# A change to a kernel

A Trainium2 kernel in raw Bass. Each change is traced through the code before it is run; then its result is given, and at the end why.

## The inputs

From the reference program:

~~~python
D_MODEL = 2048
BATCH = 1
SEQ = 512
DEPTH = 1
DEC_BATCH = 8
DEC_SEQ = 8
PAST_LEN = 4096
PAGE_SIZE = 128
MIX_WIDTH = D_MODEL
LRU_WIDTH = MIX_WIDTH // 2
LRU_HEADS = 8
LRU_BLOCK = LRU_WIDTH // LRU_HEADS
LRU_C = 8.0
CONV_W = 4
DN_WIDTH = MIX_WIDTH - LRU_WIDTH
DN_HEADS = 8
DN_DK = 128
DN_DV = DN_WIDTH // DN_HEADS
DN_KEY = DN_HEADS * DN_DK
DN_CONV_CH = 2 * DN_KEY + DN_WIDTH
DN_CHUNK = 64
IN_COLS = 2 * LRU_WIDTH + DN_CONV_CH + DN_WIDTH + 2 * DN_HEADS
PEER_HEADS = 8
PEER_NKEYS = 128
PEER_N_EXPERTS = PEER_NKEYS * PEER_NKEYS
PEER_QDIM = 256
PEER_HALF = PEER_QDIM // 2
PEER_TOPK = 16
PEER_BLOCK = 128
NORM_EPS = 1e-6
kernel_name = 'hymba_rglru_gdn_peer_adaln_step'
~~~

The reference program's inputs, by name, type and shape:

~~~text
x_prompt: float32 [1, 512, 2048]
x_sample: float32 [8, 8, 2048]
state_lru_conv: float32 [1, 8, 3, 1024]
state_lru_h: float32 [1, 8, 1024]
state_dn_conv: float32 [1, 8, 3, 3072]
state_dn_S: float32 [1, 8, 8, 128, 128]
c_prompt: float32 [1, 2048]
c_sample: float32 [8, 2048]
w_ada: float32 [1, 2048, 12288]
b_ada: float32 [1, 12288]
norm_mix_w: float32 [1, 2048]
norm_ffn_w: float32 [1, 2048]
w_in: float32 [1, 2048, 6160]
lru_conv_w: float32 [1, 4, 1024]
lru_conv_b: float32 [1, 1024]
lru_wa: float32 [1, 8, 128, 128]
lru_ba: float32 [1, 1024]
lru_wx: float32 [1, 8, 128, 128]
lru_bx: float32 [1, 1024]
lru_lambda: float32 [1, 1024]
dn_conv_w: float32 [1, 4, 3072]
dn_A_log: float32 [1, 8]
dn_dt_bias: float32 [1, 8]
dn_norm_w: float32 [1, 128]
w_out: float32 [1, 2048, 2048]
peer_wq: float32 [1, 2048, 2048]
peer_subkeys: float32 [1, 8, 2, 128, 128]
peer_u: float32 [1, 16384, 2048]
peer_v: float32 [1, 16384, 2048]
final_norm_w: float32 [2048]
~~~

## The kernel

This version passes the check below. Parts that the changes do not touch are left out, as marked.

~~~python
from contextlib import ExitStack
import numpy as np
import concourse.bass as bass
from concourse import mybir
ALU = mybir.AluOpType
ACT = mybir.ActivationFunctionType
AX = mybir.AxisListType
F32 = mybir.dt.float32
F32R = mybir.dt.float32r
U32 = mybir.dt.uint32
P = 128
D = 2048
KT = D // P
# ... lines 14 to 17 left out
HT = T // 2
NC = 1 + NB
H = 8
# ... lines 21 to 31 left out
HALF = 8 * P
# ... lines 33 to 86 left out
class Nth:
    def __init__(self, c, i=0, per=0):
        self.c, self.i, self.per = c, i, per
        self.n = c + i * per
        self.slot = c % 4
        assert per % 4 == 0
    def plus(self, j):
        return Nth(self.c + j, self.i, self.per)
# ... lines 95 to 99 left out
def build(nc, a):
    stack = ExitStack()
    with stack:
# ... lines 103 to 120 left out
        raw_at = base[0]
        raw = sb("raw", [P, 2, HALF])
        whi = sb("whi", [P, 4, HALF], F32R)
# ... lines 124 to 131 left out
        after = base[0]
# ... lines 133 to 139 left out
        whole_halves = [(act_hi, act_lo, slice(th * HT, (th + 1) * HT)) for th in range(2)]
        parted = [(hi_s, lo_s, slice(0, SPT)), (hi_d, lo_d, slice(0, DT))]
        gps = ps("gps", [P, 4, NBANK])
# ... lines 143 to 149 left out
        W = Sems()
        W.loaded0, W.loaded1, W.hi, W.lo, W.used = sems(stack, "w_loaded0", "w_loaded1", "w_hi", "w_lo", "w_used")
        W.lo_dve, = sems(stack, "w_lo_dve")
        w_row = sems(stack, *(f"w_row{n}" for n in range(RING)))
        W.act_steps, W.dve_steps = sems(stack, "w_act_steps", "w_dve_steps")
        act_total, dve_total = [0], [0]
        W.loaded2, W.loaded3 = sems(stack, "w_loaded2", "w_loaded3")
        w_loaded = [W.loaded0, W.loaded1, W.loaded2, W.loaded3]
        raws = [raw[:, 0, :], raw[:, 1, :]]
        N_SHARED = 2 + 12 * H + 2 * KT + 4 * H + 18
        N_DEEP = N_SHARED - 2
        def by_dve(k):
            return k.c >= N_SHARED - 1 and k.slot == 3
        def lo_done(k):
            m = k.c - N_SHARED
            if by_dve(k):
                return W.lo_dve, m // 4 + 2 + k.i * (k.per // 4)
            if m < -4 or m < 0 and isinstance(k.n, int):
                return W.lo, k.n + 1
            return W.lo, N_SHARED + m // 4 * 3 + m % 4 + 1 + k.i * (k.per // 4 * 3)
        def deep(k):
            return k.c >= N_DEEP
        def raw_at(k):
            return (k.c - N_DEEP) % 4 if deep(k) else k.c % 2
        def raw_of(k):
            return raws[raw_at(k)]
        def loads(k):
            if not deep(k):
                return 16 * (k.c // 2 + 1) + k.i * (8 * k.per)
            before = N_DEEP // 2 if raw_at(k) < 2 else 0
            return 16 * (before + (k.c - N_DEEP) // 4 + 1) + k.i * (4 * k.per)
        def load_half(sp, src, k):
            if k.c >= N_DEEP + 2:
                sp.wait_ge(*lo_done(k.plus(-4)))
            elif not (isinstance(k.n, int) and k.n < 2):
                sp.wait_ge(*lo_done(k.plus(-2)))
            sp.dma_start(raw_of(k), src).then_inc(w_loaded[raw_at(k)], 16)
        def split_hi(act, k):
            act.wait_ge(w_loaded[raw_at(k)], loads(k))
            if not (isinstance(k.n, int) and k.n < 4):
                act.wait_ge(W.used, k.n - 3)
            act.copy(whi[:, k.slot, :], raw_of(k)).then_inc(W.hi, 1)
        def split_lo(pool, k):
            pool.wait_ge(W.hi, k.n + 1)
            pool.tensor_tensor(wlo[:, k.slot, :], raw_of(k), whi[:, k.slot, :].bitcast(F32),
                               ALU.subtract).then_inc(W.lo, 1)
        def split_lo_dve(dve, k):
            dve.wait_ge(W.hi, k.n + 1)
            dve.tensor_tensor(wlo[:, k.slot, :], raw_of(k), whi[:, k.slot, :].bitcast(F32),
                              ALU.subtract).then_inc(W.lo_dve, 1)
        def gemm_dense(pe, k, half, bank):
            pe.wait_ge(*lo_done(k))
            for kk in range(8):
                kt = half * 8 + kk
                hi, lo = (w[:, k.slot, kk * P:(kk + 1) * P] for w in (whi, wlo))
                for n, (w, x) in enumerate(((hi, hi_d), (hi, lo_d), (lo, hi_d))):
                    m = pe.matmul(gps[:, bank, 0:DT], w, x[:, kt, :],
                                  start=(kt == 0 and n == 0), stop=(kt == KT - 1 and n == 2))
            m.then_inc(W.used, 1)
        def gemm_part(pe, k, half, pair, first, count, ready=None, parts=whole_halves):
            if first == 0:
                pe.wait_ge(W.lo, k.n + 1)
            for kk in range(first, first + count):
                kt = half * 8 + kk
                if ready:
                    ready(pe, kt)
                hi, lo = (w[:, k.slot, kk * P:(kk + 1) * P] for w in (whi, wlo))
                for n, (w, part) in enumerate(((hi, 0), (hi, 1), (lo, 0))):
                    for th in range(2):
                        cols = parts[th][2]
                        m = pe.matmul(gps[:, 2 * pair + th, 0:cols.stop - cols.start], w, parts[th][part][:, kt, cols],
                                      start=(kt == 0 and n == 0), stop=(kt == KT - 1 and n == 2))
            if first + count == 8:
                m.then_inc(W.used, 1)
            return m
        def bc(ap, shape):
            return ap.broadcast_to(list(shape))
        def samples(ap):
            return ap[:, TP:T].rearrange("p (b s) -> p b s", b=NB)
        def padded(ap, first, count):
            return ap[:, SB0:SB0 + NB * SP].rearrange("p (b s) -> p b s", b=NB)[:, :, first:first + count]
        ctx0 = stack.enter_context(ExitStack())
        S = Sems()
        S.consts, S.x, S.c, S.silu, S.ones = sems(ctx0, "p0_consts", "p0_x", "p0_c", "p0_silu", "p0_ones")
        S.sq, S.sqpe, S.stat, S.cs_hi, S.cs_lo = sems(ctx0, "p0_sq", "p0_sqpe", "p0_stat", "p0_cs_hi", "p0_cs_lo")
        S.rows, S.tr, S.added, S.pair = sems(ctx0, "p0_rows", "p0_tr", "p0_added", "p0_pair")
        s_wada = sems(ctx0, "p0_wada0", "p0_wada1", "p0_wada2", "p0_wada3")
        S.hi, S.lo_dve, S.lo_pool, S.used = sems(ctx0, "p0_hi", "p0_lo_dve", "p0_lo_pool", "p0_used")
        at2 = [after]
        gcol = sb("gcol", [P, H, NTT], at=at2)
        sp16 = sb("sp16", [P, H], at=at2)
        p3at = at2[0]
        lam = sb("lam", [P, H], at=at2)
        headv = sb("headv", [P, 2], at=at2)
        big = [sb(f"big{n}", [P, T], at=at2) for n in range(6)]
        small = [sb(f"small{n}", [P, H], at=at2) for n in range(5)]
        rowT = sb("rowT", [P, 4, T], at=at2)
        at0 = [act_at]
        KQ = 4
        wada = sb("wada", [P, 4, KQ, NBANK], at=at0)
        wada_hi = sb("wada_hi", [P, 4, KQ, NBANK], F32R, at=at0)
        at0 = [at2[0]]
        xT = sb("xT", [P, KT, T], at=at0)
        rB = sb("rB", [P, T], at=at0)
        amod = sb("amod", [P, KT, NC], at=at0)
        tmp = sb("tmp", [P, 4, T], at=at0)
        arow = sb("arow", [P, 2, NBANK], at=at0)
        ct = sb("ct", [P, KT, NC], at=at0)
        cs = sb("cs", [P, KT, NC], at=at0)
        sq = sb("sq", [P, 2, T], at=at0)
        csr = sb("csr", [P, KT, 2 * NC], F32R, at=at0)
        pair = sb("pair", [P, NC], at=at0)
        wada_lo = [sb(f"wada_lo{n}", [P, KQ, NBANK], F32R, at=[at]) for n, at in enumerate(
            (p3at, p3at + KQ * NBANK * 4, act_at + 8 * KQ * NBANK * 4, wlo_at + 2 * HALF * 4))]
        NGA = 6 * D // NBANK
        ON_POOL = 1
        ON_DVE = (0, 2, 3)
        def wada_lo_done(g, q):
            if q == ON_POOL:
                return S.lo_pool, g + 1
            return S.lo_dve, g * 3 + (ON_DVE.index(q) + 1)
        with nc.Block() as block:
            @block.sync
            def _(sp):
                sp.dma_start(const[:, :], a["consts"]).then_inc(S.consts, 16)
                sp.dma_start(vecs[:, :], a["vecs"]).then_inc(S.consts, 16)
                sp.dma_start(ct[:, :, :], a["c_t"]).then_inc(S.c, 16)
# ... lines 277 to 285 left out
                for n in range(2):
                    load_half(sp, a["w_ba"][n], Nth(n))
            def wada_rest(eng, g, q, sem):
                eng.wait_ge(S.hi, g * 4 + (q + 1))
                eng.tensor_tensor(wada_lo[q][:, :, :], wada[:, q], wada_hi[:, q].bitcast(F32), ALU.subtract).then_inc(sem, 1)
            @block.gpsimd
            def _(pool):
# ... lines 293 to 295 left out
                for n in range(2):
                    split_lo(pool, Nth(n))
            @block.scalar
            def _(act):
# ... lines 300 to 309 left out
                def wada_rounded(g):
                    for q in range(4):
                        act.wait_ge(s_wada[q], g * 16 + 16)
                        if not (isinstance(g, int) and g == 0):
                            act.wait_ge(S.used, g * 4 + (q - 3))
                        act.copy(wada_hi[:, q], wada[:, q]).then_inc(S.hi, 1)
# ... lines 316 to 324 left out
                for n in range(2):
                    split_hi(act, Nth(n))
            @block.tensor
            def _(pe):
# ... lines 329 to 337 left out
                pe.wait_ge(S.pair, 1)
                def products(g, slot):
                    if not (isinstance(g, int) and g < 2):
                        pe.wait_ge(S.rows, g - 1)
                    for q in range(4):
                        pe.wait_ge(*wada_lo_done(g, q))
                        for kk in range(KQ):
                            k = q * KQ + kk
                            pe.matmul(gps[0:2 * NC, slot, :], csr[:, k, :], wada_hi[:, q, kk, :],
                                      start=(k == 0), stop=False)
                            m = pe.matmul(gps[0:2 * NC, slot, :], csr[:, k, :], wada_lo[q][:, kk, :],
                                          start=False, stop=(k == KT - 1))
                        m.then_inc(S.used, 1)
                def turn(g, slot):
# ... lines 352 to 354 left out
                    for c in range(4):
                        m = pe.matmul(gps[:, 2 + slot, c * NC:(c + 1) * NC], arow[0:2 * NC, slot, c * P:(c + 1) * P],
                                      pair[0:2 * NC, :], start=True, stop=True)
# ... lines 358 to 368 left out
            def _(dve):
# ... lines 370 to 372 left out
                dve.tensor_tensor(pair[0:2 * NC, :], ident[0:2 * NC, 0:NC], ident[0:2 * NC, NC:2 * NC],
                                  ALU.add).then_inc(S.pair, 1)
# ... lines 375 to 377 left out
                def copy_row(g, slot):
                    dve.wait_ge(S.used, g * 4 + 4)
                    if not (isinstance(g, int) and g < 2):
                        dve.wait_ge(S.tr, g - 1)
                    dve.tensor_copy(arow[0:2 * NC, slot, :], gps[0:2 * NC, slot, :]).then_inc(S.rows, 1)
                def add_bias(g, slot):
                    dve.wait_ge(S.tr, g + 1)
                    turned = gps[:, 2 + slot, 0:4 * NC].rearrange("p (c n) -> p c n", n=NC)
# ... lines 386 to 388 left out
                def group(g, slot):
                    wada_rest(dve, g, 0, S.lo_dve)
                    if not isinstance(g, int) or g >= 1:
                        copy_row(g - 1, 1 - slot)
                    wada_rest(dve, g, 2, S.lo_dve)
                    if not isinstance(g, int) or g >= 2:
                        add_bias(g - 2, slot)
# ... lines 396 to 406 left out
        M.h, M.hi, M.lo_dve, M.lo_pool = sems(stack, "mod_h", "mod_hi", "mod_lo_dve", "mod_lo_pool")
        M.scales, M.normed, M.prompt = sems(stack, "mod_scales", "mod_normed", "mod_prompt")
        def modulate(before, src, rstd, amod, tmp, weight, shift, scale, layout):
            per = len(layout)
            on_dve = [k for k in range(KT) if k % 3 != 0]
            def rest(eng, k, sem):
                for hi, lo, cols in layout:
                    eng.tensor_tensor(lo[:, k, :], tmp[:, k % 4, cols], hi[:, k, :].bitcast(F32),
# ... lines 415 to 419 left out
            def dve_part(dve):
# ... lines 421 to 425 left out
                for k in range(KT + 2):
# ... lines 427 to 436 left out
                    if k - 2 in on_dve:
                        dve.wait_ge(M.hi, before + per * (k - 1))
                        rest(dve, k - 2, M.lo_dve)
            def act_part(act):
                act.wait_ge(M.scales, before // KT + 1)
                for k in range(KT):
# ... lines 443 to 448 left out
                    for hi, lo, cols in layout:
                        act.copy(hi[:, k, :], t[:, cols]).then_inc(M.hi, 1)
            def pool_part(pool):
                for k in range(KT):
                    if k not in on_dve:
                        pool.wait_ge(M.hi, before + per * (k + 1))
# ... lines 455 to 459 left out
        with ExitStack() as c2:
# ... lines 461 to 466 left out
            with nc.Block() as block:
                @block.sync
                def _(sp):
                    sp.dma_start(lam[:, :], a["lam_t"]).then_inc(S.in_, 16)
                    sp.dma_start(headv[0:H, :], a["head_v"]).then_inc(S.in_, 16)
                    for n in range(2 * AHEAD + 2):
                        load_half(sp, a["w_in"][n], Nth(2 + n))
# ... lines 474 to 477 left out
                def _(pool):
                    first_h[2](pool)
                    for n in range(2 * AHEAD + 2):
                        split_lo(pool, Nth(2 + n))
                @block.tensor
                def _(pe):
                    for n in range(2):
                        m = gemm_part(pe, Nth(n), n, 1, 0, 8, first_h[3])
                    pe.matmul(dps[:, 3, 0:1], ones[:, :], ones[:, 0:1], start=True, stop=True).then_inc(S.mm, 1)
                    for tile in range(AHEAD):
# ... lines 488 to 490 left out
                        for half in range(2):
                            gemm_part(pe, Nth(2 + 2 * tile + half), half, tile, 0, 8)
# ... lines 493 to 499 left out
                def _(act):
# ... lines 501 to 503 left out
                    for n in range(2):
                        split_hi(act, Nth(2 + n))
# ... lines 506 to 513 left out
                    for n in (4, 5):
                        split_hi(act, Nth(n))
# ... lines 516 to 522 left out
                    for n in range(6, 2 * AHEAD + 4):
                        split_hi(act, Nth(n))
# ... lines 525 to 603 left out
        N4 = 2 + 12 * H
        MIXES = 5
        mixin = sb("mixin", [P, KT, T], at=[after - KT * T * 4])
        with ExitStack() as c3:
            S = Sems()
            S.mix, S.mixhi, S.mixlo, S.mixlast = sems(c3, "p3_mix", "p3_mixhi", "p3_mixlo", "p3_mixlast")
# ... lines 610 to 614 left out
            S.evq, S.evk, S.evv, S.evz, S.cvq = sems(c3, "p3_evq", "p3_evk", "p3_evv", "p3_evz", "p3_cvq")
            S.cvk, S.cvv, S.slq = sems(c3, "p3_cvk", "p3_cvv", "p3_slq")
            S.rowsl, S.sq, S.nrm, S.invn, S.prod = sems(c3, "p3_rowsl", "p3_sq", "p3_nrm", "p3_invn", "p3_prod")
            S.gram, S.mind, S.expd, S.ktk, S.uinit = sems(c3, "p3_gram", "p3_mind", "p3_expd", "p3_ktk", "p3_uinit")
            S.tini, S.tcop, S.lm, S.qlev, S.qcop = sems(c3, "p3_tini", "p3_tcop", "p3_lm", "p3_qlev", "p3_qcop")
            S.dlev, S.upd, S.xs, S.rts, S.rtt = sems(c3, "p3_dlev", "p3_upd", "p3_xs", "p3_rts", "p3_rtt")
            S.rcs, S.vsm, S.vms, S.ats, S.oss = sems(c3, "p3_rcs", "p3_vsm", "p3_vms", "p3_ats", "p3_oss")
            S.dss0, S.dss1, S.sup0, S.sup1, S.rp = sems(c3, "p3_dss0", "p3_dss1", "p3_sup0", "p3_sup1", "p3_rp")
            S.rcp, S.vp, S.vcp, S.op, S.sup = sems(c3, "p3_rcp", "p3_vp", "p3_vcp", "p3_op", "p3_sup")
            S.ocp, S.osq, S.onrm, S.oinv, S.oout = sems(c3, "p3_ocp", "p3_osq", "p3_onrm", "p3_oinv", "p3_oout")
            S.sload, S.stcl, S.o_out, S.st_out, S.sst_out = \
                sems(c3, "p3_sload", "p3_stcl", "p3_o_out", "p3_st_out", "p3_sst_out")
            S.conv_out, = sems(c3, "p3_conv_out")
            spent_outs = range(S.mix.num, S.conv_out.num + 1)
            NL = LEVELS - 1
            SLOTS = 48
            def do_turns(eng, body, sem=None, total=None, steps=0):
                ch = Chain(eng, sem, total or [0])
                body(0, None, ch)
                with eng.Fori(1, H - 1) as i:
                    ch.enter(i - 1, steps)
                    body(i, i - 1, ch)
                ch.leave(H - 2)
                body(H - 1, H - 2, ch)
                body(None, H - 1, ch)
            def head_half(h, j):
                return Nth(2 + 12 * h + j) if isinstance(h, int) else Nth(2 + j, h, 12)
            def prefetched(h, j):
                return isinstance(h, int) and h == 0 and j < 2 * AHEAD + 2
            with nc.Block() as block:
                @block.sync
                def _(sp):
                    def body(h, g, ch):
                        A, B = h is not None, g is not None
                        for j in range(12):
                            if j == 2 and A:
                                if not isinstance(h, int) or h:
                                    sp.wait_ge(S.cvv, h)
                                    sp.wait_ge(S.scan, h)
                                sp.dma_start(pack[:, :], row(a["pack"], h)).then_inc(S.pack, 16)
                            if j == 1 and B:
                                sp.wait_ge(S.sst_out, g * 16 + 16)
                                sp.dma_start(sst[:, :, :], a["dn_s"][:, bass.ds(g, 1)].rearrange(
                                    "b h p v -> p (b h) v")).then_inc(S.sload, 16)
                            if A and not prefetched(h, j):
                                load_half(sp, row(a["w_in"], h * 12 + j), head_half(h, j))
                            if j == 9 and A:
                                sp.wait_ge(S.lruout, h + 1)
                                sp.dma_start(row(mixD, h), gy[:, :]).then_inc(S.lrust, 16)
                                sp.dma_start(row(a["lru_h_t"], h), hlast[:, :]).then_inc(S.lrust, 16)
                                if B:
                                    sp.wait_ge(S.prod, g + 1)
                                r = rowsD[h:h + 1] if isinstance(h, int) else rowsD[bass.ds(h, 1)]
                                sp.dma_start(rows[:, :, :].rearrange("p r t -> p (r t)"),
# ... lines 669 to 674 stand in the diff
                    for k in range(0, KT - 1, MIXES):
# ... lines 676 to 682 stand in the diff
                    def body(h, g, ch):
                        if h is not None:
                            for j in range(12):
# ... lines 686 to 711 stand in the diff
                                        if not isinstance(h, int) or h:
                                            pe.wait_ge((S.evv, S.evz)[tile], h)
                                    else:
                                        pe.wait_ge((S.sigr, S.sigi, S.evq, S.evk)[tile - 2], h + 1)
                                if later or tile >= AHEAD:
                                    gemm_part(pe, head_half(h, tile * 2 + part // 4), part // 4, pair, part % 4 * 2, 2)
                            if e == 3 and B:
                                pe.wait_ge(S.sq, g + 1)
                                for n in range(2):
                                    for th in range(2):
                                        m = pe.matmul(dps[:, 2 * n + th, 0:HT], ones[:, :],
                                                      sqs[:, n, th * HT:(th + 1) * HT], start=True, stop=True)
                                m.then_inc(S.nrm, 1)
                            if e == 9 and B:
                                pe.wait_ge(S.prod, g + 1)
                                for t in range(NTT):
                                    n = CH if t < NCH else TS
                                    c = slice(t * CH, t * CH + n)
                                    o = (dps[:, 0, c], dps[:, 1, c], dps[:, 3, c]) if t < NCH else (
                                        dps[0:TS, 2, 0:TS], dps[0:TS, 2, TS:2 * TS], dps[0:TS, 2, 2 * TS:2 * TS + P])
                                    pe.matmul(o[0], kc[:, c], kb[:, c], start=True, stop=True)
                                    pe.matmul(o[1], kc[:, c], qc[:, c], start=True, stop=True)
                                    m = pe.transpose(o[2], kgd[:, c], ident)
                                m.then_inc(S.gram, 1)
                            if e == 14 and A:
                                pe.wait_ge(S.convx, h + 1)
                                pe.wait_ge(S.evx, h + 1)
                                for th in range(2):
                                    m = pe.matmul(gps[:, th, 0:CONVW // 2], pack[:, 116:244],
                                                  xc[:, th * (CONVW // 2):(th + 1) * (CONVW // 2)], start=True, stop=True)
                                m.then_inc(S.gr, 1)
                            if e == 12 and B:
                                pe.wait_ge(S.uinit, g + 1)
                                pe.wait_ge(S.ktk, g + 1)
                                for t in range(NCH):
                                    c = slice(t * CH, (t + 1) * CH)
                                    pe.transpose(dps[:, 0, c], um[:, c], ident)
                                pe.transpose(dps[0:TS, 3, 0:TS], um[0:TS, TP:T], const[0:TS, 0:TS]).then_inc(S.tini, 1)
                            if e == 13 and B:
                                pe.wait_ge(S.sload, g * 16 + 16)
                                pe.wait_ge(S.tcop, g + 1)
                                for b in range(NB):
                                    m = pe.matmul(dps[:, 3, 192 + b * 16:192 + (b + 1) * 16], sst[:, b, :],
                                                  nkq[:, b, :, :], start=True, stop=True)
                                m.then_inc(S.xs, 1)
                            for l in range(1, LEVELS):
                                if e == 12 + 3 * (l - 1) + 2 and B:
                                    pe.wait_ge(S.lm, g * (LEVELS - 1) + l)
                                    if l == 1:
                                        pe.wait_ge(S.rts, g + 1)
# ... lines 762 to 836 left out
                def _(act):
                    def split(h, j):
                        split_hi(act, head_half(h, j))
                    def body(h, g, ch):
# ... lines 841 to 843 left out
                        def tile_done(tile):
                            act.wait_ge(W.used, head_half(h, 2 * tile + 1).n + 1)
# ... lines 846 to 862 left out
                        for e in range(SLOTS):
# ... lines 864 to 937 left out
                            if e == 40 and A:
                                evacuate(4, 1, (S.cvq, h + 1), S.evv)
# ... lines 940 to 967 left out
                        if A:
# ... lines 969 to 973 left out
                            act.activation(zc[:, HT:T], gps[:, 3, 0:HT], ACT.Silu).then_inc(S.evz, 1)
# ... lines 975 to 982 left out
                def _(dve):
# ... lines 984 to 990 left out
                    def body(h, g, ch):
# ... lines 992 to 997 left out
                        def conv(n, pad, out, ready, done, bias=None):
                            src = pads[:, pad, :]
                            dve.wait_ge(ready, h + 1)
# ... lines 1001 to 1019 left out
                        for e in range(SLOTS):
# ... lines 1021 to 1147 left out
                                conv(0, 1, e2, S.evq, S.cvq)
                            if e == 34 and A:
                                conv(1, 0, em, S.evk, S.cvk)
                            for t in range(NCH):
                                if e == 32 + 4 * t and B:
                                    dve.wait_ge(S.vp, g * NCH + t + 1)
                                    dve.tensor_copy(vn[:, 0, :], dps[:, 1, 0:P]).then_inc(S.vcp, 1)
                                if e == 33 + 4 * t and B:
                                    dve.wait_ge(S.op, g * NCH + t + 1)
                                    stt(st[:, :], st[:, :], eglast[:, t:t + 1], dps[:, 3, 0:P], ALU.mult,
                                        ALU.add).then_inc(S.sup, 1)
                                    dve.wait_ge(S.sup, g * NCH + t + 1)
                            if e == 42 and A:
                                dve.wait_ge(S.slq, h + 1)
                                conv(2, 1, e2, S.evv, S.cvv)
                            if e == 47 and B:
                                dve.wait_ge(S.oinv, g + 1)
                                dve.wait_ge(S.ocp, g + 1)
                                ch(stt(kb[:, :], kb[:, :], dnw, sqs[:, 1, :], ALU.mult, ALU.mult))
                                tt(kb[:, :], kb[:, :], zc, ALU.mult).then_inc(S.oout, 1)
                                dve.wait_ge(S.oout, g + 1)
                    do_turns(dve, body, W.dve_steps, dve_total, DVE_STEPS_A_TURN)
                    dve.wait_ge(S.mixlast, 1)
                    dve.tensor_tensor(act_lo[:, KT - 1, :], kb[:, :], act_hi[:, KT - 1, :].bitcast(F32),
                                      ALU.subtract).then_inc(S.mixlo, 1)
        N5 = N4 + 2 * KT
        X = Sems()
        X.saved, = sems(stack, "x_saved")
        at4 = [after]
        x1T = sb("x1T", [P, KT, T], at=at4)
        rB2 = sb("rB2", [P, T], at=at4)
        amod2 = sb("amod2", [P, KT, NC], at=at4)
        tmp2 = sb("tmp2", [P, 4, T], at=at4)
        p5at = at4[0]
        xin = sb("xin", [P, 2, T], at=at4)
        sq4 = sb("sq4", [P, 2, T], at=at4)
        def halves2(t):
            return t.rearrange("p (a t) -> p a t", a=2)
        def square_sums(pe, S, sq, m, first, last, banks=dps):
            pe.wait_ge(S.sq, m + 1)
            for th in range(2):
                r = pe.matmul(banks[:, th, 0:HT], ones[:, :], sq[:, th * HT:(th + 1) * HT], start=first, stop=last)
            r.then_inc(S.sqpe, 1)
        with ExitStack() as c4:
            S = Sems()
            S.xl0, = sems(c4, "p4_xl0")
            S.xl1, S.x1, S.sq, S.sqpe = sems(c4, "p4_xl1", "p4_x1", "p4_sq", "p4_sqpe")
            s_xl = [S.xl0, S.xl1]
            with nc.Block() as block:
                @block.sync
# ... lines 1198 to 1205 stand in the diff
                            if j < 2:
                                sp.wait_ge(S.x1, i * 2 + (j - 1))
                                sp.dma_start(xin[:, j, :], a["x_t"][:, bass.ds(i * 2 + j, 1), :].rearrange(
                                    "p k t -> p (k t)")).then_inc(s_xl[j], 16)
                    for n in range(2):
                        load_half(sp, a["w_q"][n], Nth(N5 + n))
                    sp.wait_ge(S.x1, KT)
                    sp.dma_start(x1D, x1T[:, :, :]).then_inc(X.saved, 16)
# ... lines 1214 to 1221 stand in the diff
                    for n in range(2):
                        split_hi(act, Nth(N5 + n))
                    act.wait_ge(S.sqpe, KT)
                    ch(act.activation(halves2(rB2[:, :]), dps[:, 0:2, 0:HT], ACT.Ln, bias=eps[:, :], scale=1.0 / D))
                    ch(act.activation(rB2[:, :], rB2[:, :], ACT.Exp, scale=-0.5))
                @block.gpsimd
# ... lines 1228 to 1235 stand in the diff
                    for n in range(2):
                        split_lo(pool, Nth(N5 + n))
                @block.tensor
                def _(pe):
                    def tile(m, k, pair):
                        if not (isinstance(m, int) and m < 2):
# ... lines 1242 to 1249 stand in the diff
                        square_sums(pe, S, sq4[:, 1, :], i * 2 - 1, False, False)
                        tile(i * 2 + 1, Nth(N4 + 2, i, 4), 1)
                        square_sums(pe, S, sq4[:, 0, :], i * 2, False, False)
                    square_sums(pe, S, sq4[:, 1, :], KT - 1, False, True)
                @block.vector
                def _(dve):
                    ch = Chain(dve, W.dve_steps, dve_total)
                    def residual(m, i, s):
                        n = N4 + 2 * s + 2
                        dve.wait_ge(W.used, n + i * 4)
                        dve.wait_ge(s_xl[s], i * 16 + 16)
                        at = bass.ds(m, 1)
                        x1 = x1T[:, at, :].rearrange("p k t -> p (k t)")
                        gate = modT[:, bass.ds(m + 2 * KT, 1), :].rearrange("p k n -> p (k n)")
                        pr = 2 * s
                        last = gps[:, pr + 1, TP - HT:HT].rearrange("p (b s) -> p b s", b=NB)
                        ch(dve.tensor_tensor(samples(x1), last, bc(gate[:, 1:NC].unsqueeze(2), [P, NB, NS]), ALU.mult))
                        ch(dve.tensor_tensor(x1[:, TP:T], x1[:, TP:T], xin[:, s, TP:T], ALU.add))
                        ch(dve.scalar_tensor_tensor(x1[:, 0:HT], gps[:, pr, 0:HT], gate[:, 0:1], xin[:, s, 0:HT],
                                                    ALU.mult, ALU.add))
                        dve.scalar_tensor_tensor(x1[:, HT:TP], gps[:, pr + 1, 0:TP - HT], gate[:, 0:1],
                                                 xin[:, s, HT:TP], ALU.mult, ALU.add).then_inc(S.x1, 1)
                        dve.wait_ge(S.x1, m + 1)
                        if not (isinstance(m, int) and m < 2):
                            dve.wait_ge(S.sqpe, m - 1)
                        dve.tensor_tensor(sq4[:, s, :], x1, x1, ALU.mult).then_inc(S.sq, 1)
                    residual(0, 0, 0)
                    residual(1, 0, 1)
                    with dve.Fori(1, KT // 2) as i:
                        ch.enter(i - 1, 6)
                        residual(i * 2, i, 0)
                        residual(i * 2 + 1, i, 1)
                    ch.leave(KT // 2 - 1)
        second_h = modulate(KT, x1T, rB2, amod2, tmp2, normw[1], 3 * KT, 4 * KT, two_layouts)
        N7 = N5 + 4 * H
        EARLY = 2
        at5 = [after]
        clo = sb("clo", [P, EARLY, NG, DT], F32R, at=at5)
        early = sb("early", [P, EARLY, NG, DT], at=[after])
        spi = sb("spi", [P, NST, H * TOPK], U32, at=at5)
        spg = sb("spg", [P, NST, H * TOPK], at=at5)
        xrow = sb("xrow", [P, D], at=at5)
        p7at = at5[0]
        identr = sb("identr", [P, P], F32R, at=[const_at + C_LEVEL * 4])
        rows4 = dps.rearrange("p b n -> p (b n)")
        slots = sb("slots", [P, NTT, 3, H * TOPK], at=at5)
        p6at = at5[0]
        at5 = [p5at]
        qt = sb("qt", [P, 2, T], at=at5)
        keys = sb("keys", [P, 2, NKEY], at=at5)
# ... lines 1300 to 1316 left out
        with ExitStack() as c5:
# ... lines 1318 to 1335 left out
            with nc.Block() as block:
                @block.sync
                def _(sp):
                    def body(h):
                        for j in range(4):
                            if not prefetched(h, j):
                                load_half(sp, row(a["w_q"], h * 4 + j), wq_half(h, j))
# ... lines 1343 to 1348 left out
                    for n in range(8 * EARLY):
                        load_half(sp, a["u"][n], Nth(N7 + n))
                    for n in range(2):
                        load_half(sp, a["v"][n], Nth(N7 + 8 * EARLY + n))
                @block.gpsimd
                def _(pool):
                    def body(h):
                        for j in range(4):
                            if not prefetched(h, j):
                                split_lo(pool, wq_half(h, j))
                    second_h[2](pool)
                    head_turns(pool, body)
                    for n in range(8 * EARLY + 2):
                        split_lo(pool, Nth(N7 + n))
                @block.tensor
                def _(pe):
# ... lines 1365 to 1375 left out
                    def body(h):
                        later = not isinstance(h, int) or h > 0
                        for s in range(2):
                            if later:
                                pe.wait_ge(S.qev, h * 2 + (s - 1))
                            for half in range(2):
                                gemm_part(pe, wq_half(h, 2 * s + half), half, s, 0, 8,
# ... lines 1383 to 1389 left out
                    def to_rows(tile):
                        for kt in range(KT):
                            o = rows4[:, kt * P:(kt + 1) * P]
                            pe.matmul(o, hi_s[:, kt, tile * P:(tile + 1) * P], identr[:, :], start=True, stop=False)
                            m = pe.matmul(o, lo_s[:, kt, tile * P:(tile + 1) * P], identr[:, :], start=False, stop=True)
# ... lines 1395 to 1399 left out
                    for c in range(EARLY * NG):
# ... lines 1401 to 1405 left out
                        for half in range(2):
                            gemm_dense(pe, Nth(N7 + 2 * c + half), half, c % 2)
                @block.scalar
                def _(act):
# ... lines 1410 to 1416 left out
                    def body(h):
                        later = not isinstance(h, int) or h > 0
                        for s in range(2):
                            for j in (2 * s + 2, 2 * s + 3):
                                split_hi(act, wq_half(h, j))
                            act.wait_ge(W.used, wq_half(h, 2 * s + 1).n + 1)
# ... lines 1423 to 1439 left out
                    for j in (2, 3):
                        split_hi(act, Nth(N7 + j))
# ... lines 1442 to 1445 left out
                    for c in range(EARLY * NG):
                        if c:
                            for j in (2 * c + 2, 2 * c + 3):
                                split_hi(act, Nth(N7 + j))
                        act.wait_ge(W.used, N7 + 2 * c + 2)
# ... lines 1451 to 1457 left out
                def _(dve):
# ... lines 1459 to 1474 left out
                    def body(h):
# ... lines 1476 to 1482 left out
                        for out, first, second in (
                                (cand[:, :, 0:WIDE], topv[:, :, 0, 0:4], topv[:, :, 1, :]),
                                (cand[:, :, WIDE:NCAND], topv[:, :, 0, 4:TOPK], topv[:, :, 1, 0:NARROW])):
                            both = [P, NTT, first.shape[2], second.shape[2]]
                            m = dve.tensor_tensor(out.rearrange("p t (a b) -> p t a b", b=both[3]),
                                                  bc(first.unsqueeze(3), both), bc(second.unsqueeze(2), both), ALU.add)
# ... lines 1489 to 1534 left out
        used_last, used = {}, {}
        for n in range(NSP):
            if n == RING0:
                free[0:0] = range(RING0, RING)
            slot = free.pop(0)
            if n != LAST0:
                free.append(slot)
            row_slot.append(slot)
            row_before.append(used_last.get(slot))
            used[slot] = used.get(slot, 0) + 1
            row_turn.append(used[slot])
            used_last[slot] = n
# ... lines 1547 to 1562 left out
        with ExitStack() as c6:
            S = Sems()
            S.tr, S.trev, S.first, S.apool, S.advec = sems(c6, "p6_tr", "p6_trev", "p6_first", "p6_apool", "p6_advec")
            S.b, S.mm, S.ev, S.out0, S.out1 = sems(c6, "p6_b", "p6_mm", "p6_ev", "p6_out0", "p6_out1")
            s_out = [S.out0, S.out1]
            with nc.Block() as block:
# ... lines 1569 to 1621 left out
                def _(pool):
# ... lines 1623 to 1625 left out
                    with pool.Fori(0, NGB // 4) as i:
                        for o in range(1, OCTS, 2):
                            pool.wait_ge(S.first, i * (OCTS // 2) + (o + 1) // 2)
                            times_gate(pool, o, tokens(i, o)).then_inc(S.apool, 1)
                @block.vector
                def _(dve):
# ... lines 1632 to 1638 left out
                    with dve.Fori(0, NGB // 4) as i:
                        ch.enter(i, OCTS // 2)
                        for o in range(OCTS):
                            dve.wait_ge(S.mm, i * QUADS + (2 * o + 2))
                            m = compare(ga[:, o % 2], 0, tokens(i, o))
                            if o % 2:
                                m.then_inc(S.first, 1)
# ... lines 1646 to 1668 left out
        with ExitStack() as c7:
# ... lines 1670 to 1716 left out
            with nc.Block() as block:
                @block.sync
                def _(sp):
# ... lines 1720 to 1725 left out
                    def A(g, buf, k, after):
                        for j in range(2 * NG):
                            if j == 0:
                                load_gates(g, buf)
                            if j < 6:
                                load_half(sp, row(a["u"], g * 8 + (j + 2)), k.plus(j + 2))
                            else:
                                load_half(sp, row(a["v"], g * 8 + (j - 6 - 8)), after.plus(j - 6))
                    def B(g, buf, k, after):
                        for s in range(8):
                            if s < 6:
                                load_half(sp, row(a["v"], g * 8 + (s + 2)), k.plus(s + 2))
                            elif not isinstance(g, int):
                                load_half(sp, row(a["u"], g * 8 + (s - 6 + 16)), after.plus(s - 6))
                            elif after is not None:
                                load_half(sp, row(a["v"], g * 8 + (s - 6 + 8)), after.plus(s - 6))
                            if isinstance(g, int) and after is not None and s >= 4:
                                sp.wait_ge(W.used, N7 + 16 * NGRP - 16)
# ... lines 1744 to 1750 left out
                def _(pool):
# ... lines 1752 to 1758 left out
                    def lo(k):
                        if not by_dve(k):
                            split_lo(pool, k)
# ... lines 1762 to 1780 left out
                def _(pe):
# ... lines 1782 to 1790 left out
                    def A(g, buf, k, after):
                        for c in range(NG):
                            pe.wait_ge(S.clo, g * NG + (c - 1))
                            for half in range(2):
                                gemm_dense(pe, k.plus(2 * c + half), half, c % 2)
                    def B(g, buf, k, after):
# ... lines 1797 to 1800 left out
                        for s in range(8):
# ... lines 1802 to 1804 left out
                            slot = k.plus(s).slot
                            for dt in range(2):
                                pe.wait_ge(S.acc, g * KT + (2 * s + dt + 1))
                                for c in range(NG):
                                    cols = slice(c * 2 * P + dt * P, c * 2 * P + (dt + 1) * P)
                                    for n, (w, x) in enumerate(((whi, chi), (whi, clo), (wlo, chi))):
                                        m = pe.matmul(gps[:, 2 + dt, 0:DT], w[:, slot, cols], x[:, buf, c, :],
                                                      start=(c == 0 and n == 0), stop=(c == NG - 1 and n == 2))
                                m.then_inc((S.vd, W.used)[dt], 1)
# ... lines 1814 to 1823 left out
                def _(act):
                    def A(g, buf, k, after):
                        for c in range(NG):
                            for j in (2 * c + 2, 2 * c + 3):
                                split_hi(act, k.plus(j) if j < 8 else after.plus(j - 8))
                            act.wait_ge(W.used, k.plus(2 * c + 1).n + 1)
# ... lines 1830 to 1833 left out
                    def B(g, buf, k, after):
                        for s in range(8):
                            if s < 6:
                                split_hi(act, k.plus(s + 2))
                            elif after is not None:
                                split_hi(act, after.plus(s - 6))
# ... lines 1840 to 1857 left out
                def _(dve):
# ... lines 1859 to 1914 left out
                    def B(g, buf, k, after):
                        dve.wait_ge(S.acc, g * KT + 2)
                        for s in range(8):
                            for dt in range(2):
                                if dt == 0:
                                    dve.wait_ge(S.vd, g * 8 + (s + 1))
                                else:
                                    dve.wait_ge(W.used, k.plus(s).n + 1)
# ... lines 1923 to 1983 left out
def layout(i):
# ... lines 1985 to 2019 left out
    return {
# ... lines 2021 to 2034 left out
        "w_out": halves(np_("w_out")[0]),
# ... lines 2036 to 2072 left out
~~~

## The check

Each version is built for the chip and then run in the instruction-level simulator with its race detector on. The run must end, and the outputs must be finite and agree with the reference within bounds. A version can fail by a data race, a semaphore race, a deadlock, NaN or inf, wrong values, a read of memory that it has not written, or a refusal by the build. The simulator fills memory that was never written with NaN and refuses most reads of bytes that still belong to an earlier tile.

## Change 1, to the kernel above

~~~diff
--- before.py
+++ after.py
@@ -669,6 +669,8 @@
                                              r.rearrange("h r t -> h (r t)").broadcast_to([P, 4 * T])
                                              ).then_inc(S.rowsl, 16)
                     do_turns(sp, body)
+                    for n in range(2):
+                        load_half(sp, a["w_out"][n], Nth(N4 + n))
                     sp.wait_ge(W.used, N4)
                     sp.wait_ge(S.lrust, 32 * H)
                     sp.wait_ge(S.o_out, 16 * H)
@@ -676,7 +678,7 @@
                         sp.dma_start(mixin[:, k:k + MIXES, :], mixD[k:k + MIXES].rearrange("k p t -> p k t")
                                      ).then_inc(S.mix, 16)
                         sp.wait_ge(S.mix, 16 * (k // MIXES + 1))
-                    for n in range(2):
+                    for n in range(2, 4):
                         load_half(sp, a["w_out"][n], Nth(N4 + n))
                 @block.gpsimd
                 def _(pool):
@@ -686,26 +688,39 @@
                                 if not prefetched(h, j):
                                     split_lo(pool, head_half(h, j))
                     do_turns(pool, body)
+                    def w_out_half(n):
+                        k = Nth(N4 + n)
+                        pool.wait_ge(w_loaded[raw_at(k)], loads(k))
+                        pool.wait_ge(W.used, k.n - 3)
+                        pool.tensor_copy(whi[:, k.slot, :], raw_of(k)).then_inc(W.hi, 1)
+                        split_lo(pool, k)
+                    for n in range(2):
+                        w_out_half(n)
                     for k in range(KT - 1):
                         pool.wait_ge(S.mix, 16 * (k // MIXES + 1))
                         pool.tensor_copy(act_hi[:, k, :], mixin[:, k, :]).then_inc(S.mixhi, 1)
                         pool.wait_ge(S.mixhi, k + 1)
                         pool.tensor_tensor(act_lo[:, k, :], mixin[:, k, :], act_hi[:, k, :].bitcast(F32),
                                            ALU.subtract).then_inc(S.mixlo, 1)
-                    for n in range(2):
-                        k = Nth(N4 + n)
-                        pool.wait_ge(w_loaded[raw_at(k)], loads(k))
-                        pool.wait_ge(W.used, k.n - 3)
-                        pool.tensor_copy(whi[:, k.slot, :], raw_of(k)).then_inc(W.hi, 1)
-                        split_lo(pool, k)
+                    for n in range(2, 4):
+                        w_out_half(n)
                 @block.tensor
                 def _(pe):
+                    def mixed(pe, kt):
+                        pe.wait_ge(S.mixlo, kt + 1)
+                    def out_ahead(n):
+                        m, kt = n // 8, n % 8 * 2
+                        if n % 8 == 0:
+                            pe.wait_ge((S.evv, S.evz)[m], H)
+                        gemm_part(pe, Nth(N4 + 2 * m + kt // 8), kt // 8, m, kt % 8, min(2, KT - 1 - kt), mixed)
                     def body(h, g, ch):
                         A, B = h is not None, g is not None
                         later = not isinstance(h, int) or h > 0
                         for e in range(SLOTS):
                             tile, part = e // 8, e % 8
                             pair = tile % 2
+                            if not A and 14 <= e < 30:
+                                out_ahead(e - 14)
                             if A:
                                 if part == 0:
                                     if tile < 2:
@@ -1198,8 +1213,6 @@
                 def _(sp):
                     for n in range(2):
                         sp.dma_start(xin[:, n, :], a["x_t"][:, n, :]).then_inc(s_xl[n], 16)
-                    for n in range(2, 4):
-                        load_half(sp, a["w_out"][n], Nth(N4 + n))
                     with sp.Fori(1, KT // 2) as i:
                         for j in range(4):
                             load_half(sp, row(a["w_out"], i * 4 + j), Nth(N4 + j, i, 4))
@@ -1214,8 +1227,6 @@
                 @block.scalar
                 def _(act):
                     ch = Chain(act, W.act_steps, act_total)
-                    for j in (2, 3):
-                        split_hi(act, Nth(N4 + j))
                     with act.Fori(1, KT // 2) as i:
                         for j in range(4):
                             split_hi(act, Nth(N4 + j, i, 4))
@@ -1228,8 +1239,6 @@
                 def _(pool):
                     pool.sem_clear(spent)
                     pool.sem_clear(spent_outs)
-                    for j in (2, 3):
-                        split_lo(pool, Nth(N4 + j))
                     with pool.Fori(1, KT // 2) as i:
                         for j in range(4):
                             split_lo(pool, Nth(N4 + j, i, 4))
@@ -1242,8 +1251,8 @@
                             pe.wait_ge(S.x1, m - 1)
                         for half in range(2):
                             gemm_part(pe, k.plus(half), half, pair, 0, 8)
-                    tile(0, Nth(N4), 0)
-                    tile(1, Nth(N4 + 2), 1)
+                    for m in range(2):
+                        gemm_part(pe, Nth(N4 + 2 * m + 1), 1, m, 7, 1)
                     square_sums(pe, S, sq4[:, 0, :], 0, True, False)
                     with pe.Fori(1, KT // 2) as i:
                         tile(i * 2, Nth(N4, i, 4), 0)
~~~

### Trace

1. Hunks in order.
- a: sync, phase 3: `load_half` of `w_out` 0, 1 moves ahead of `sp.wait_ge(W.used, N4)`; raw slots, `w_loaded`, `W.lo`.
- b: sync: after the `mixin` loads, halves 2, 3 are loaded instead of 0, 1.
- c: pool: `w_out_half` for 0, 1 before the mix loop and 2, 3 after it; `whi`, `wlo`, `W.hi`, `W.lo`, `act_hi`, `act_lo`.
- d: PE: `out_ahead` in the last turn (`not A`), e = 14..29; gps banks 0..3, `S.mixlo`, `S.evv`, `S.evz`, `W.used`.
- e, f, g: phase 4 loses the sync load, `split_hi` and `split_lo` of halves N4+2, N4+3.
- h: phase 4 PE: `tile(0)` and `tile(1)` are replaced by kt 15 only, for each pair.

2. Numbers. N4 = 2 + 96 = 98. N_SHARED = 2 + 96 + 32 + 32 + 18 = 180, so halves 98..101 are not deep and not `by_dve`. `lo_done(k)` gives `W.lo, k.n + 1`. Halves 98, 99, 100, 101 use whi slots 2, 3, 0, 1 and raw slots 0, 1, 0, 1. Their `loads` values are 800, 800, 816, 816.

3. `out_ahead` trips.
- n=0: m 0, kt 0, half 98, first 0, count 2.
- n=3: kt 6, first 6; 6+2 = 8, so `W.used` goes to 99.
- n=4: half 99, first 0.
- n=7: kt 14, first 6, count min(2, 1) = 1; 7 ≠ 8, no increment.
- n=8: m 1, half 100.
- n=11: increment, `W.used` = 100.
- n=12: half 101, waits `W.lo` ≥ 102.
- n=15: kt 14, no increment.
Phase 3 ends with `W.used` = 100. The increments come from halves 98 and 100, not 98 and 99.

4. Does the raw ring close? The load of 98 waits `W.lo` ≥ 97 and the load of 99 waits ≥ 98, both from the last head's `split_lo`. The load of 100 waits ≥ 99 (split of 98) and 101 waits ≥ 100. Each overwrite of a raw slot follows the last read of it. One DMA is in flight per `w_loaded` semaphore.

5. whi/wlo overwrite in `w_out_half`: the wait is `W.used` ≥ 95, 96, 97, 98. Half 98 takes the slot of half 94, whose increment is the 95th. Half 101 takes the slot of 97, the 98th. All four are met by the last head's matmuls. `W.hi`: half 98's copy could race with act's `split_hi` of 97? The pool's `split_lo(97)` waited `W.hi` ≥ 98 earlier in its own queue, so all act increments are in, and the pool's copy is the 99th.

6. Deadlock in phase 3? PE at n=0 needs `W.lo` ≥ 99 and `S.mixlo` ≥ 1. `mixlo` needs the `mixin` load, which needs `W.used` ≥ 98, `S.lrust` ≥ 256 and `S.o_out` ≥ 16·H = 128. The `mixD` rows 0..14 hold 8 LRU heads and 7 delta heads. The printed wait is 128; the line that increments `S.o_out` is left out. The last head's output goes directly through `kb` (`S.mixlast`, `act_lo[:, KT - 1, :]` from `kb`), and `range(0, KT - 1, MIXES)` loads only 15 rows. That suggests head 7 is not reloaded.

7. The count must be resolved. If `o_out` took 16 only per head store, 7 stores give 112 and the passing code would hang at 128. So 8 increments of 16 exist, for g = 0..7 or with one extra store. A line of the diff context, `sp.wait_ge(S.o_out, 16 * H)`, is unchanged. If the eighth increment is the store of head 7's output, it follows `S.oout` ≥ 8 at DVE e = 47 of the last turn. That needs PE's work at e ≥ 32 (`S.vp`, `S.op`, the `oinv` chain), which now sits behind `out_ahead(0)` at e = 14. The cycle would be PE → `mixlo` → `S.mix` → `o_out` → `oout` → PE. The incrementing line is left out. The name and the value 16·H fit one store per head, all H heads. The alternative is that a head's store is issued one turn later or carries another meaning, which still gives at most 7 head outputs before head 7 ends. An eighth increment before e = 14 would need another store on that semaphore, and none is printed.

8. Is there a reason for the passing code to wait for head 7? `mixin` is placed at `after - KT * T * 4`, and the mix loop overwrites `act_hi` and `act_lo`, which `W.used` ≥ 98 frees. Waiting for all H stores was harmless there, because nothing on PE depended on the mix inside phase 3. The change creates that dependence and leaves the count at H.

9. Remaining places, assuming no hang. Banks: `S.evv` ≥ 8 frees pair 0 (tile 4) and `S.evz` ≥ 8 frees pair 1 (tile 5). The only other printed gps users in the turn (e == 14) are under `A`. `start` is set at kt 0 only and `stop` at kt 15 in phase 4. The Trainium skill, PSUM — Partial Sum Buffer, states that bits stay set until the next `first_mm` matmul in that bank, so the group may span blocks. `S.mixlo`: the pool gives 15 increments and DVE gives one more after `S.mixlast`. PE now waits on values 1..15, and DVE's increment comes at the end of the last turn, after PE's waits.

10. Phase 4 counts. `W.used` enters at 100. The kt 15 of half 99 makes it 101 and that of half 101 makes it 102. `residual(0, 0, 0)` has `n = N4 + 2 * s + 2` = 100 and waits `dve.wait_ge(W.used, 100)`, which is already met on entry. DVE then reads gps banks 0, 1 after only `s_xl[0]` ≥ 16, while PE's kt 15 matmuls write those banks with nothing ordering them. `residual(1)` waits 102, which is correct.

11. The whi ring in phase 4. `split_hi(102)` waits `W.used` ≥ 99 for slot 2 (half 98), which is fine. `split_hi(103)` waits ≥ 100 and overwrites slot 3, which half 99's kt 15 matmul still reads. That wait is also met on entry, so this is a second unordered pair. Both follow directly from printed lines.

12. Weighing. The races of steps 10 and 11 are certain once phase 4 is reached. The deadlock of step 7 would come first, in phase 3, and would hold on every schedule. It depends on head 7's store being the eighth `o_out` increment, on an unseen line, but the printed value 16·H with H heads and the unchanged wait point that way. A version in which only seven increments came before the wait could not have passed, and no extra store is printed. The forecast is a hang at `out_ahead(0)` on `S.mixlo`, with the phase 4 data race as the alternative.

Verdict before the run: it deadlocks (chance of passing: 4 in 100).

### Result

The version failed with a data race.

~~~text
PsumBankConflict: PSUM bank conflict (core 0): DVE READ(gps) and the earlier PE WRITE(gps) both use PSUM bank 1, partitions 0-31, and nothing orders them: the earlier instruction is PE instruction #6921 and engine DVE is only synchronized with PE instructions through #6915.
Prior Instruction I-6113 :  PE Matmult out=[dt.float32@gps_set+512:[[2048, 128], [1, 288]]] in=[dt.float32r@act_hi_57_set+8928:[[9216, 128], [1, 288]], dt.float32r@wlo_56_set+3968:[[4096, 128], [1, 128]]] start_tensor_calc=False stop_tensor_calc=True tile_size=(128, 128) tile_position=(0, 0)  update:S[w_used]++1
Current Instruction I-6357 : DVE TensorTensor wait:S[p4_xl0]>=16 out=[dt.float32@x1T_5943_set+512:[[9216, 128], [1, 64]]] in=[dt.float32@gps_set+736:[[2048, 128], [1, 64]], dt.float32@modT_51_set+289:[[864, 128], [1, 8], [0, 8]]] op=AluOpType.mult  update:S[w_dve_steps]++1
~~~

## Trying a fix

Step 10 found this fault. PE #6921 is half 99's kt 15 matmul into bank 1, taking `w_used` to 101. DVE's read there waited only for 100. Step 11's `whi` slot 3 overwrite is the same slip. Both readers need 101, `N4 + 3`; later counts are correct.

~~~diff
--- before.py
+++ after.py
@@ -1228,4 +1228,5 @@
                 def _(act):
                     ch = Chain(act, W.act_steps, act_total)
+                    act.wait_ge(W.used, N4 + 3)
                     with act.Fori(1, KT // 2) as i:
                         for j in range(4):
@@ -1283,4 +1284,5 @@
                             dve.wait_ge(S.sqpe, m - 1)
                         dve.tensor_tensor(sq4[:, s, :], x1, x1, ALU.mult).then_inc(S.sq, 1)
+                    dve.wait_ge(W.used, N4 + 3)
                     residual(0, 0, 0)
                     residual(1, 0, 1)
~~~

PE increments `W.used` for halves 98, 100, 99, 101 in that order, so 101 proves pair 0 and slot 3 are finished. Neither kt 15 group waits for phase 4's DVE or scalar work, so the added waits close no cycle. From half 102 on, count and half order agree again, and `residual(1, 0, 1)` already waits for 102. The remaining risk is a fault later in phase 4 or in left-out lines that this conflict hid. Chance of passing: 88 in 100.

The patched version passed the check.

The pass confirms that waiting for 101 orders the reported read, with no hang; the patched version was not run on a chip. It cures the fault and keeps the products ahead. The scalar wait stands before half 102's split, which needs only 99, so that split is also ordered after half 99's last matmuls, which it does not need. No run tested the scalar wait alone. "Both readers" above is wrong of the scalar engine: DVE reads bank 1, but `split_hi` writes `whi` slot 3, which PE still reads.

## Why change 1 failed

The rule comes from the code: `W.used` ≥ n+1 means that half n is consumed only if half n's increment is among the first n+1. A wait that stands for a half's last matmul has to name at least the value which that matmul supplies.

Before the change, phase 4's PE ran `tile(0, Nth(N4), 0)` whole before `tile(1, Nth(N4 + 2), 1)`, so the 100th increment was half 99's last matmul, and it protected both DVE's read of pair 0 and the scalar engine's overwrite of slot 3.

A chip is exposed too: DVE could read a sum lacking kt 15. The Trainium skill, PSUM — Partial Sum Buffer, states that two engines in one bank and quadrant at once raise a collision error and mostly read wrong data. How the timing falls on a chip is not run.

The trace in hindsight. Step 10 found the reported fault with correct numbers, but step 12 ranked an unproven hang above it.

Step 7 admitted "The incrementing line is left out", then argued that an eighth increment "would need another store on that semaphore, and none is printed". Step 12 repeated "no extra store is printed". No increment of `S.o_out` is printed at all, so that absence showed nothing. The cycle rested on the semaphore's name and the count 16·H, whereas steps 3 and 10 rested on printed lines, and that alone should have put the race first. Step 8 took the same guess as fact when it spoke of "Waiting for all H stores"; the count of 128 is met without PE work behind `out_ahead(0)`.

No hang exists: the run reached phase 4, and the patched version keeps both `sp.wait_ge(S.o_out, 16 * H)` and `out_ahead`.

Step 11's second race, `split_hi` of half 103 waiting for 100 before overwriting slot 3, follows from the code but is not named by the message. The patched version lacks it, since the scalar engine waits for 101 before its loop.

To carry over. When a change splits or reorders work that increments a counting semaphore, list which instruction now supplies each value and recheck every wait that names that value. Rank a race shown by printed lines above a deadlock whose cycle passes through an increment that is not printed.
